# Hybrid decoder layer: three mixers over input and memory, then mixture-of-experts

A Trainium2 kernel in raw Bass, and a series of changes to it. Each change is traced through the code, then its result is given.

ACT and the DVE normalise the input and the memory, PE transposes them for `hT` and `memT`, and numbered units 0 to 34 project, gate and attend through four PSUM banks. PE, ACT and the DVE follow the same list `walk`; PE raises `unit_ps` once per unit, and the engine that evacuates a unit of the walk raises `unit_act` or `unit_dve`. The value and memory projections in units 8, 9, 12 and 13 split each operand into a high float32r part, written by ACT, and a low part, written by the DVE, and PE sums three products. Early buffers share SBUF with the four 24 KB expert slots of the ring and with the region at `o_A`, so SP's weight loads wait on `unit_ps` and later counters. The expert phase then runs pairs of experts in octets, and PE scatters their outputs into the `ACC` banks.

## The inputs

The reference program's inputs, by name, type and shape:

~~~text
x: float32 [1, 256, 1024]
mem: float32 [1, 256, 1024]
norm_mix_g: float32 [1, 1024]
norm_mem_g: float32 [1, 1024]
w_in: float32 [1, 1024, 2304]
conv_w: float32 [1, 4, 256]
conv_b: float32 [1, 256]
w_rgate: float32 [1, 4, 64, 64]
b_rgate: float32 [1, 256]
w_igate: float32 [1, 4, 64, 64]
b_igate: float32 [1, 256]
lru_lambda: float32 [1, 256]
w_mem_kv: float32 [1, 1024, 512]
q_norm_g: float32 [1, 64]
k_norm_g: float32 [1, 64]
g_out_sb: float32 [1, 512]
g_out_rg: float32 [1, 256]
g_out_ca: float32 [1, 256]
w_out: float32 [1, 1024, 1024]
norm_ffn_g: float32 [1, 1024]
w_router: float32 [1, 1024, 64]
router_bias: float32 [1, 64]
w_gate_e: float32 [1, 64, 1024, 256]
w_up_e: float32 [1, 64, 1024, 256]
w_down_e: float32 [1, 64, 256, 1024]
w_gate_sh: float32 [1, 1024, 256]
w_up_sh: float32 [1, 1024, 256]
w_down_sh: float32 [1, 256, 1024]
~~~

## The kernel

This version passes the check below. Parts that the changes do not touch are left out, as marked.

~~~python
import concourse.bass as bass
from concourse import mybir
from contextlib import ExitStack
def hybrid_decoder_layer(
    nc: bass.Bass,
    x, mem, norm_mix_g, norm_mem_g, w_in, conv_w, conv_b, w_rgate, b_rgate, w_igate, b_igate, lru_lambda,
    w_mem_kv, q_norm_g, k_norm_g, g_out_sb, g_out_rg, g_out_ca, w_out, norm_ffn_g, w_router, router_bias,
    w_gate_e, w_up_e, w_down_e, w_gate_sh, w_up_sh, w_down_sh, out,
):
    F32, F32R, BF16, I32 = mybir.dt.float32, mybir.dt.float32r, mybir.dt.bfloat16, mybir.dt.int32
    ALU = mybir.AluOpType
    ACT = mybir.ActivationFunctionType
    AX = mybir.AxisListType
    P = 128
    _, SEQ, D = x.shape
    NT = SEQ // P
    KD = D // P
    HD = 64
    SB, RG, CA = 512, 256, 256
    SB_HEADS, CA_HEADS = SB // HD, CA // HD
    NE, GROUPS, DE = w_router.shape[2], 8, w_gate_e.shape[3]
    EG = NE // GROUPS
    KH = DE // P
    SLOTS = 64
    PAIRS = NE // 2
    EPS = 1e-6
    HUGE = 3.0e38
    SCALE = HD ** -0.5
    RING = 4
    KB = 1024
# ... lines 31 to 36 left out
    def at(name, offset, shape, dt=F32):
        return nc.alloc_sbuf_tensor_at(name, shape, dt, offset=offset)
    class Space:
        def __init__(self, offset):
            self.offset = offset
        def __call__(self, name, shape, dt=F32):
            t = at(name, self.offset, shape, dt)
            n = 1
            for s in shape[1:]:
                n *= s
            self.offset += (n * (2 if dt == BF16 else 4) + 31) // 32 * 32
            return t
    ring_gu = [at(f"ring_gu{s}", o_ring + 24 * KB * s, [P, 2, KD, DE]) for s in range(RING)]
    ring_d = [at(f"ring_d{s}", o_ring + 24 * KB * s + 16 * KB, [P, KH, D]) for s in range(RING)]
    xn = at("xn", o_ring, [P, NT, D])
    memn = at("memn", o_ring + 8 * KB, [P, NT, D])
    x_in = at("x_in", o_ring + 24 * KB, [P, NT, D])
    hT = at("hT", o_ring + 48 * KB, [P, KD, SEQ])
    memT = at("memT", o_ring + 56 * KB, [P, KD, SEQ])
    hT_hi = at("hT_hi", o_ring + 16 * KB, [P, KD, SEQ], F32R)
    hT_lo = at("hT_lo", o_ring + 24 * KB, [P, KD, SEQ], F32R)
    wV_hi = at("wV_hi", o_ring + 32 * KB, [P, KD, 512], F32R)
    w_kv_hi = at("w_kv_hi", o_A, [P, KD, 512], F32R)
    memT_hi = at("memT_hi", o_A + 16 * KB, [P, KD, SEQ], F32R)
    memT_lo = at("memT_lo", o_A + 24 * KB, [P, KD, SEQ], F32R)
    w_kv_lo = at("w_kv_lo", o_ring + 72 * KB, [P, KD, 2 * CA], F32R)
    w_kv = at("w_kv", o_ring + 72 * KB, [P, KD, 2 * CA])
    ca_raw = at("ca_raw", o_ring + 64 * KB, [P, 2, NT, CA])
    ca_sq = at("ca_sq", o_ring + 68 * KB, [P, 2, NT, CA])
    mem_in = at("mem_in", o_ring + 88 * KB, [P, NT, D])
    wA = [at(f"wA{g}", o_A + 8 * KB * g, [P, KD, 256]) for g in range(4)]
    wo = at("wo", o_A, [P, KD, D])
    xg = [at(f"xg{b}", o_A + 16 * KB * b, [P, KD, 512]) for b in range(2)]
    s_sg = at("s_sg", o_A + 24 * KB, [P, NT, DE])
# ... lines 71 to 88 left out
    NZ = 3 * P
# ... lines 90 to 127 left out
    S = [rt(f"S{b}", [P, SEQ], F32R) for b in range(2)]
# ... lines 129 to 155 left out
    MIX, MEM, GOUT, CW, CB, BR, BI, LAM, QN, KN = 0, 8, 16, 24, 32, 34, 36, 38, 40, 41
    with ExitStack() as ctx:
        ps = ctx.enter_context(nc.psum_tensor("ps", [P, 8, 512], F32))
        U, T, Y, ACC = 0, 1, (2, 3), (4, 5, 6, 7)
# ... lines 160 to 172 left out
        ) = [ctx.enter_context(nc.semaphore(name)) for name in """
# ... lines 174 to 185 left out
        wA_loaded = [ctx.enter_context(nc.semaphore(f"wA_loaded{g}")) for g in range(4)]
        wR_loaded = [ctx.enter_context(nc.semaphore(f"wR_loaded{g}")) for g in range(3)]
        gu_loaded = [ctx.enter_context(nc.semaphore(f"gu_loaded{i}")) for i in range(RING)]
        d_loaded = [ctx.enter_context(nc.semaphore(f"d_loaded{i}")) for i in range(RING)]
# ... lines 190 to 193 left out
            ("unit", 4), ("split_w", 0), ("unit", 5), ("split_w", 1), ("unit", 6), ("unit", 7), ("memT", 0)]
        for i in range(1, 15):
            walk.append(("unit", 7 + i))
            if i <= 8:
                walk.append(("z", i - 1))
            if 3 <= i <= 10:
                walk.append(("t", i - 3))
            if 4 <= i <= 11:
                walk.append(("av", i - 4))
            walk += {1: [("split_a", 1)], 2: [("split_w", 2)], 3: [("split_w", 3)], 5: [("log1p", 0)], 7: [("ca_square", 0)], 8: [("ca_norm", 0)], 9: [("conv", 0)],
                     11: [("gelu", 0)]}.get(i, [])
        rg_cols = {14: (0, 0), 15: (0, P), 16: (1, 0), 17: (1, P)}
        SUMS = (26, 33, 34)
        projections = [(g, t, half) for gs, ts in (((0,), (0, 1)), ((1, 2), (0,)), ((1, 2), (1,)))
                       for g in gs for t in ts for half in range(2)]
        ACT_K, DVE_K = [0, 1, 4, 5], [2, 3, 6, 7]
        def freed(eng, n):
            count = owner[:n + 1].count(owner[n])
            eng.wait_ge(unit_act if owner[n] == "act" else unit_dve, count)
        def slot(j):
            return (j + 1) % RING
        def fills(it, j):
            return 4 * it + (j + 1) // RING + 1
        def load_expert(sp, n_slot, gate_src, up_src, down_src):
            sp.dma_start(ring_gu[n_slot][:, 0], gate_src.rearrange("(p k) n -> p k n", k=KD)).then_inc(gu_loaded[n_slot], 16)
            sp.dma_start(ring_gu[n_slot][:, 1], up_src.rearrange("(p k) n -> p k n", k=KD)).then_inc(gu_loaded[n_slot], 16)
            sp.dma_start(ring_d[n_slot][:], down_src.rearrange("(p k) n -> p k n", k=KH)).then_inc(d_loaded[n_slot], 16)
        @block.sync
        def _(sp):
            def cols(c, n):
                return w_in[0][:, c:c + n].rearrange("(k p) n -> p k n", p=P)
            sp.dma_start(x_in[:], x[0].rearrange("(t p) d -> p t d", p=P)).then_inc(x_loaded, 16)
            def rows(v, n):
                return v.rearrange("(a p) -> a p", a=n)
# ... lines 228 to 235 left out
                    sp.dma_start(vecs[QN + i:QN + i + 1, half * HD:(half + 1) * HD], rows(v, 1)).then_inc(vec_loaded, 16)
            for g in range(4):
                sp.dma_start(wA[g][:], cols(256 * g, 256)).then_inc(wA_loaded[g], 16)
            sp.dma_start(mem_in[:], mem[0].rearrange("(t p) d -> p t d", p=P)).then_inc(mem_loaded, 16)
            sp.dma_start(wV[:], cols(2 * SB, SB)).then_inc(wV_loaded, 16)
            for g in (2, 0, 1):
                if g == 0:
                    sp.dma_start(w_kv[:], w_mem_kv[0].rearrange("(k p) n -> p k n", p=P)).then_inc(kv_loaded, 16)
                sp.dma_start(wR[g][:], cols(3 * SB + 256 * g, 256)).then_inc(wR_loaded[g], 16)
            sp.wait_ge(unit_ps, 10)
            load_expert(sp, 1, w_gate_e[0, 0], w_up_e[0, 0], w_down_e[0, 0])
            sp.wait_ge(unit_ps, 14)
            sp.dma_start(wo[:], w_out[0].rearrange("(k p) n -> p k n", p=P)).then_inc(wo_loaded, 16)
            sp.wait_ge(o_ps, SB_HEADS)
            load_expert(sp, 0, w_gate_sh[0], w_up_sh[0], w_down_sh[0])
            sp.wait_ge(unit_ps, 20)
            for e in (1, 2):
                load_expert(sp, slot(e), w_gate_e[0, e], w_up_e[0, e], w_down_e[0, e])
            sp.wait_ge(s_down_ps, 1)
            load_expert(sp, slot(3), w_gate_e[0, 3], w_up_e[0, 3], w_down_e[0, 3])
            sp.wait_ge(cum_dve, 1)
            with sp.Fori(0, (NE - 4) // 4) as i:
                for half in range(2):
                    p = 2 * i + half
                    done = nc.sync.value_load(cum[0:1, bass.ds(2 * p + 2, 1)], min_val=0, max_val=NE)
                    sp.wait_ge(ov_gu_ps, 2 * done + 1)
                    sp.wait_ge(gu_ps, 2 * p + 2)
                    for side in range(2):
                        e = 4 * i + 2 * half + side + 4
# ... lines 265 to 279 left out
        def _(pool):
            chain = [0]
            def link(ins):
                chain[0] += 1
                ins.then_inc(pool_chain, 1)
                pool.wait_ge(pool_chain, chain[0])
            def diagonal(t, value_off, cmp, lo, n):
                return pool.affine_select(out=t, in_=t, compare_op=cmp, fill=value_off, base=lo, pattern=[[-1, n]],
                                          channel_multiplier=1)
# ... lines 289 to 325 left out
            pool.tensor_tensor(y_sq[:, 0, :], y_sq[:, 0, :], y_sq[:, 1, :], ALU.add).then_inc(ysum_pool, 1)
            pool.wait_ge(unit_ps, 26)
            pool.dma_start(g_ffn[:], norm_ffn_g[0].partition_broadcast(P)).then_inc(gffn_loaded, 16)
            for k in (4, 6):
# ... lines 330 to 333 left out
            link(pool.memset(ylo[:].bitcast(F32), 0.0))
            pool.memset(S[1][:].bitcast(F32), 0.0).then_inc(zeroed, 1)
        @block.scalar
        def _(act):
            chain = [0]
            def link(ins):
                chain[0] += 1
                ins.then_inc(act_chain, 1)
                act.wait_ge(act_chain, chain[0])
            def squares(src, col, n0):
                for t in range(NT):
                    if n0 + t:
                        act.wait_ge(ssq_act, n0 + t)
                    nc.scalar.activation(ca_sq[:].rearrange("p a t c -> p (a t c)"), src[:, t, :], ACT.Square,
                                         accum_out=stat[:, col + t:col + t + 1]).then_inc(ssq_act, 1)
            def root(col, n):
                act.wait_ge(xn_dve, n)
                nc.scalar.activation(stat[:, col + 2:col + 4], stat[:, col + 2:col + 4], ACT.Sqrt).then_inc(std_act, 1)
# ... lines 352 to 356 left out
            root(0, 1)
            for w, t in ((w_rgate, wg_r), (w_igate, wg_i)):
                wv = w[0].rearrange("(j two) c d -> two c j d", two=2)
                for half in range(2):
                    act.dma_start(t[half * HD:(half + 1) * HD], wv[half]).then_inc(wg_loaded, 16)
            act.wait_ge(vec_dve, 1)
            for k in ACT_K:
                act.wait_ge(xT_ps, k // 2 + 1)
                nc.scalar.mul(hT[:, k, :], ps[:, 4 + k // 2, k % 2 * SEQ:(k % 2 + 1) * SEQ], vec[:, MIX + k:MIX + k + 1]).then_inc(xT_act, 1)
            act.wait_ge(lam_dve, 1)
            nc.scalar.activation(lam[:, 1, :], lam[:, 0, :], ACT.Exp).then_inc(lam_act, 1)
            def evac(n):
                act.wait_ge(unit_ps, n + 1)
                b = ps[:, n % 4, :]
                if n < 8:
                    nc.scalar.copy(qk[:, n, :], b[:, 0:SEQ]).then_inc(unit_act, 1)
                elif n < 10:
                    nc.scalar.copy(v_sb[:, n - 8, :], b).then_inc(unit_act, 1)
                elif n < 12:
                    nc.scalar.copy(ca_raw[:, 0, n - 10, :], b[:, 0:CA]).then_inc(unit_act, 1)
                elif n < 14:
                    link(nc.scalar.copy(v_ca[:, n - 12, :], b[:, CA:2 * CA]))
                    nc.scalar.copy(ca_raw[:, 1, n - 12, :], b[:, 0:CA]).then_inc(unit_act, 1)
                elif n < 16:
                    nc.scalar.copy(xpad[:, n - 14, 3:3 + SEQ], b[:, 0:SEQ]).then_inc(unit_act, 1)
                elif n < 18:
                    nc.scalar.copy(gate[:, n - 16, :], b[:, 0:SEQ]).then_inc(unit_act, 1)
                else:
                    dst, bias = (rg_r, BR) if n == 20 else (rg_i, BI)
                    link(nc.scalar.activation(dst[:, 0, :], b[:, 0:SEQ], ACT.Sigmoid, bias=vec[:, bias:bias + 1]))
                    nc.scalar.activation(dst[:, 1, :], b[:, SEQ:2 * SEQ], ACT.Sigmoid,
                                         bias=vec[:, bias + 1:bias + 2]).then_inc(unit_act, 1)
            def evac_x2T(t):
                act.wait_ge(x2T_ps, 2 * t + 1)
                nc.scalar.copy(xn2T[:, 0:4, t * P:(t + 1) * P],
                               ps[:, 2 * t, :].rearrange("p (k q) -> p k q", k=4)).then_inc(x2T_act, 1)
            def split_a(i):
                if i:
                    act.wait_ge(unit_ps, 8)
                    act.wait_ge(memT_act, KD // 2)
                    act.wait_ge(memT_dve, KD // 2)
                else:
                    act.wait_ge(xT_act, KD // 2)
                    act.wait_ge(xT_dve, KD // 2)
                nc.scalar.copy((hT_hi, memT_hi)[i][:], (hT, memT)[i][:]).then_inc(ahi_act, 1)
            def split_w(i):
                act.wait_ge((wV_loaded, kv_loaded)[i // 2], 16)
                c = slice(i % 2 * 4, i % 2 * 4 + 4)
                nc.scalar.copy((wV_hi, w_kv_hi)[i // 2][:, c, :], (wV, w_kv)[i // 2][:, c, :]).then_inc(whi_act, 1)
            split_a(0)
            def square_and_gain(k):
                nc.scalar.activation(y_sq[:, k, :], yT[:, k, :], ACT.Square).then_inc(ysq_act, 1)
                nc.scalar.mul(yT[:, k, :], yT[:, k, :], vec[:, GOUT + k:GOUT + k + 1]).then_inc(yg_act, 1)
            for kind, n in walk:
                if kind == "unit" and owner[n] == "act":
                    evac(n)
                elif kind == "split_a":
                    split_a(n)
                elif kind == "split_w":
                    split_w(n)
                elif kind == "mem_norm":
                    act.wait_ge(mem_loaded, 16)
                    squares(mem_in, 4, 2)
                    root(4, 4)
                elif kind == "memT":
                    for k in ACT_K:
                        act.wait_ge(memT_ps, k // 2 + 1)
                        nc.scalar.mul(memT[:, k, :], ps[:, 4 + k // 2, k % 2 * SEQ:(k % 2 + 1) * SEQ],
                                      vec[:, MEM + k:MEM + k + 1]).then_inc(memT_act, 1)
                elif kind == "z":
                    act.wait_ge(z_ps, n + 1)
                    if n >= 2:
                        act.wait_ge(wT_ps, n - 1)
# ... lines 430 to 432 left out
                elif kind == "t":
                    act.wait_ge(wT_ps, n + 1)
                    nc.scalar.copy(wT[n % 2][:], ps[:, 6, 0:NZ]).then_inc(wT_act, 1)
                elif kind == "ca_norm":
                    act.wait_ge(ca_ss_dve, 1)
                    nc.scalar.activation(ca_rs[:], ca_rs[:], ACT.Sqrt).then_inc(ca_rt_act, 1)
                elif kind == "gelu":
                    act.wait_ge(unit_ps, 18)
                    for k in range(3):
                        act.wait_ge(yT_dve, k + 1)
# ... lines 443 to 453 left out
            for h in range(CA_HEADS):
                act.wait_ge(camax_dve, h + 1)
                if h >= 2:
                    act.wait_ge(unit_ps, 27 + h - 2 + 1)
                for t in range(NT):
                    ins = nc.scalar.activation(ca_p[h % 2][:, t, :], ps[:, (22 + h) % 4, t * SEQ:(t + 1) * SEQ], ACT.Exp,
# ... lines 460 to 467 left out
            for g in range(3):
                if g:
                    for i in range(2):
                        act.wait_ge(yrg_dve if g == 1 else oca_dve, i + 1)
                        square_and_gain(2 + 2 * g + i)
                freed(act, SUMS[g])
# ... lines 474 to 532 left out
        def _(dve):
            chain = [0]
            def link(ins):
                chain[0] += 1
                ins.then_inc(dve_chain, 1)
                dve.wait_ge(dve_chain, chain[0])
            def mean_eps(col, n_ssq):
                dve.wait_ge(ssq_act, n_ssq)
                nc.vector.tensor_scalar(stat[:, col + 2:col + 4], stat[:, col:col + 2], 1.0 / D, EPS, ALU.mult,
                                        ALU.add).then_inc(xn_dve, 1)
            def scale_rows(src, dst, col, n_std):
                dve.wait_ge(std_act, n_std)
                link(nc.vector.reciprocal(stat[:, col + 2:col + 4], stat[:, col + 2:col + 4]))
                for t in range(NT):
                    nc.vector.tensor_scalar(dst[:, t, :], src[:, t, :], stat[:, col + 2 + t:col + 3 + t], None,
                                            ALU.mult).then_inc(xn_dve, 1)
# ... lines 549 to 553 left out
            for k in DVE_K:
                dve.wait_ge(xT_ps, k // 2 + 1)
                nc.vector.tensor_scalar(hT[:, k, :], ps[:, 4 + k // 2, k % 2 * SEQ:(k % 2 + 1) * SEQ], vec[:, MIX + k:MIX + k + 1], None,
                                        ALU.mult).then_inc(xT_dve, 1)
            link(nc.vector.tensor_scalar(lam[:, 2, :], vec[:, LAM:LAM + 2], -1.0, None, ALU.mult))
            nc.vector.tensor_tensor(lam[:, 0, :], vec[:, LAM:LAM + 2], lam[:, 2, :], ALU.min).then_inc(lam_dve, 1)
            def log1p():
                dve.wait_ge(lam_act, 1)
                e = lam[:, 1, :]
# ... lines 563 to 574 left out
                link(nc.vector.tensor_tensor(lam[:, 6, :], lam[:, 6, :], lam[:, 5, :], ALU.add))
                nc.vector.tensor_scalar(lam[:, 7, :], lam[:, 6, :], -8.0, None, ALU.mult).then_inc(lam_dve, 1)
            def evac(n):
                dve.wait_ge(unit_ps, n + 1)
                b = ps[:, n % 4, :]
                if n < 8:
                    dst, src = qk[:, n, :], b[:, 0:SEQ]
                elif n < 10:
                    dst, src = v_sb[:, n - 8, :], b
                elif n < 12:
                    dst, src = ca_raw[:, 0, n - 10, :], b[:, 0:CA]
                elif n < 14:
                    link(nc.vector.tensor_copy(v_ca[:, n - 12, :], b[:, CA:2 * CA]))
                    dst, src = ca_raw[:, 1, n - 12, :], b[:, 0:CA]
                elif n < 16:
                    dst, src = xpad[:, n - 14, 3:3 + SEQ], b[:, 0:SEQ]
                elif n < 18:
                    dst, src = gate[:, n - 16, :], b[:, 0:SEQ]
                else:
                    j = n - 18
                    nc.vector.tensor_scalar(qkca[:, 2 * j:2 * j + 2, :], b.rearrange("p (c q) -> p c q", c=2),
                                            vec[:, QN + j:QN + j + 1], None, ALU.mult).then_inc(unit_dve, 1)
                    return
                nc.vector.tensor_copy(dst, src).then_inc(unit_dve, 1)
            def split_a(i):
                dve.wait_ge(ahi_act, i + 1)
                nc.vector.tensor_tensor((hT_lo, memT_lo)[i][:], (hT, memT)[i][:], (hT_hi, memT_hi)[i][:].bitcast(F32),
                                        ALU.subtract).then_inc(alo_dve, 1)
            def split_w(i):
                dve.wait_ge(whi_act, i + 1)
                c = slice(i % 2 * 4, i % 2 * 4 + 4)
                nc.vector.tensor_tensor((wV_lo, w_kv_lo)[i // 2][:, c, :], (wV, w_kv)[i // 2][:, c, :],
                                        (wV_hi, w_kv_hi)[i // 2][:, c, :].bitcast(F32), ALU.subtract).then_inc(wlo_dve, 1)
            split_a(0)
            def conv():
                freed(dve, 14)
                freed(dve, 15)
                for c in range(2):
                    link(nc.vector.tensor_scalar(xc[:, c, :], xpad[:, c, 3:3 + SEQ], vec[:, CW + 6 + c:CW + 7 + c],
                                                 vec[:, CB + c:CB + c + 1], ALU.mult, ALU.add))
                    for tap in range(3):
                        ins = nc.vector.scalar_tensor_tensor(xc[:, c, :], xpad[:, c, tap:tap + SEQ],
                                                             vec[:, CW + 2 * tap + c:CW + 2 * tap + c + 1], xc[:, c, :],
                                                             ALU.mult, ALU.add)
                        if tap < 2:
                            link(ins)
                        else:
                            ins.then_inc(conv_dve, 1)
            def gelu_argument():
                freed(dve, 16)
                freed(dve, 17)
                link(nc.vector.tensor_tensor(rg_g[:], gate[:], gate[:], ALU.mult))
                link(nc.vector.tensor_scalar(rg_g[:], rg_g[:], 0.044715, 1.0, ALU.mult, ALU.add))
                nc.vector.tensor_tensor(rg_g[:], rg_g[:], gate[:], ALU.mult).then_inc(gelu_dve, 1)
            for kind, n in walk:
                if kind == "unit" and owner[n] == "dve":
                    evac(n)
                elif kind == "split_a":
                    split_a(n)
                elif kind == "split_w":
                    split_w(n)
                elif kind == "mem_norm":
                    mean_eps(4, 4)
                    scale_rows(mem_in, memn, 4, 2)
                elif kind == "memT":
                    for k in DVE_K:
                        dve.wait_ge(memT_ps, k // 2 + 1)
                        nc.vector.tensor_scalar(memT[:, k, :], ps[:, 4 + k // 2, k % 2 * SEQ:(k % 2 + 1) * SEQ],
                                                vec[:, MEM + k:MEM + k + 1], None, ALU.mult).then_inc(memT_dve, 1)
                elif kind == "z":
                    if n == 0:
                        dve.wait_ge(zeroed, 1)
                    dve.wait_ge(mask_pool, 4 * n + 4)
                    b = n % 2
# ... lines 649 to 682 left out
            def ca_max(h):
                dve.wait_ge(unit_ps, 23 + h)
                link(nc.vector.reduce_max(mx[:, :, h], ps[:, (22 + h) % 4, :].rearrange("p (t m) -> p t m", t=NT), AX.X))
                nc.vector.tensor_scalar(mx[:, :, h], mx[:, :, h], -SCALE, None, ALU.mult).then_inc(camax_dve, 1)
            def ca_norm(h):
                b = h % 2
                freed(dve, 22 + h)
                sums = stat[:, 8 + 2 * b:10 + 2 * b]
                link(nc.vector.reciprocal(sums, sums))
                for t in range(NT):
                    nc.vector.tensor_scalar(ca_p[b][:, t, :], ca_p[b][:, t, :], stat[:, 8 + 2 * b + t:9 + 2 * b + t],
                                            None, ALU.mult).then_inc(cap_dve, 1)
            def ca_evac(h):
                dve.wait_ge(unit_ps, 28 + h)
                if h == 2:
                    dve.wait_ge(oca_ps, 1)
                if h == 3:
                    dve.wait_ge(unit_ps, 32)
                nc.vector.tensor_copy(ca_pT[h % 2][:], ps[:, (27 + h) % 4, :].rearrange("p (m q) -> p m q", m=2)).then_inc(unit_dve, 1)
            def ca_result(j):
                dve.wait_ge(unit_ps, 32 + j)
                nc.vector.tensor_copy(yT[:, 6 + j, :], ps[:, (31 + j) % 4, 0:SEQ]).then_inc(oca_dve, 1)
            def mean_square(g, width):
                dve.wait_ge(unit_ps, SUMS[g] + 1)
                nc.vector.tensor_scalar(g_rs[:, g, :], ps[:, SUMS[g] % 4, 0:NT], 1.0 / width, EPS, ALU.mult,
                                        ALU.add).then_inc(unit_dve, 1)
# ... lines 709 to 763 left out
            def evac_x2T(t):
                dve.wait_ge(x2T_ps, 2 * t + 2)
                nc.vector.tensor_copy(xn2T[:, 4:8, t * P:(t + 1) * P],
                                      ps[:, 2 * t + 1, :].rearrange("p (k q) -> p k q", k=4)).then_inc(x2T_dve, 1)
# ... lines 768 to 790 left out
            def shared_hidden(t):
                dve.wait_ge(s_sg_act, t + 1)
                nc.vector.tensor_tensor(s_h[:, t].rearrange("q k p -> q p k"), s_sg[:, t, :].rearrange("q (p k) -> q p k", k=KH),
                                        ps[:, t, DE:2 * DE].rearrange("q (p k) -> q p k", k=KH), ALU.mult).then_inc(s_h_dve, 1)
# ... lines 795 to 812 left out
            def build_pick(o, buf):
                for t in range(NT):
                    nc.vector.tensor_tensor(
                        pick[buf][:, t, :].rearrange("p (e s) -> p e s", s=SLOTS),
                        iota1[:, 0:SLOTS].unsqueeze(1).to_broadcast([P, 8, SLOTS]),
                        posm[:, t, bass.ds(8 * o, 8)].unsqueeze(2).to_broadcast([P, 8, SLOTS]),
                        ALU.is_equal).then_inc(pick_dve, 1)
# ... lines 820 to 843 left out
            def slot_gates(dst, sem, sides=(0, 1)):
                for part, side in enumerate(sides):
                    rws = slice(part * SLOTS, (part + 1) * SLOTS)
                    nc.vector.reduce_sum(dst[rws], ps[rws, T, SEQ + side:SEQ + side + 3:2], AX.X).then_inc(sem, 1)
            def hidden(dst, sem):
                nc.vector.tensor_tensor(dst[:].rearrange("q k p -> q p k"), e_sg[:].rearrange("q (p k) -> q p k", k=KH),
                                        ps[:, U, DE:2 * DE].rearrange("q (p k) -> q p k", k=KH), ALU.mult).then_inc(sem, 1)
            def hidden_T(sem):
                nc.vector.tensor_copy(e_hT[:], ps[:, U, 0:2 * P].rearrange("p (k t) -> p k t", k=KH)).then_inc(sem, 1)
            def overflow(p):
                c0 = nc.vector.value_load(cum[0:1, bass.ds(2 * p, 1)], min_val=0, max_val=NE)
                c2 = nc.vector.value_load(cum[0:1, bass.ds(2 * p + 2, 1)], min_val=0, max_val=NE)
                with nc.vector.If(c2 > c0):
                    c1 = nc.vector.value_load(cum[0:1, bass.ds(2 * p + 1, 1)], min_val=0, max_val=NE)
                    for side, lo, hi in ((0, c0, c1), (1, c1, c2)):
                        with nc.vector.If(hi > lo):
                            with nc.vector.Fori(lo, hi) as j:
                                overflow_item(2 * p + side, side, j, j - lo)
# ... lines 862 to 884 left out
            def octets(it, gather_last):
                for j in range(8):
# ... lines 887 to 898 left out
                    hidden_T(hTs_dve)
                    dve.wait_ge(S_act, p + 2)
                    slot_gates(gslot[:, j % 2:j % 2 + 1], gslot_dve)
                    dve.wait_ge(gslot_dve, 2 * p + 2)
                    for half in range(2):
                        dve.wait_ge(yhi_act, 2 * p + half + 2)
                        c = slice(half * 512, (half + 1) * 512)
                        nc.vector.scalar_tensor_tensor(ylo[:, c], ps[:, Y[half], :], gslot[:, j % 2:j % 2 + 1],
                                                       yhi[:, c].bitcast(F32), ALU.mult, ALU.subtract).then_inc(ylo_dve, 1)
            dve.sem_inc(hTs_dve, 1)
            dve.sem_inc(ylo_dve, 1)
# ... lines 910 to 918 left out
        def _(pe):
# ... lines 920 to 922 left out
            nc.tensor.transpose(ps[:, 3, 0:42], vecs[:], ident[0:42, 0:42]).then_inc(vec_ps, 1)
            def transposes(src, b0, sem):
                for k in range(KD):
                    for t in range(NT):
                        c = (k % 2) * SEQ + t * P
                        last = nc.tensor.transpose(ps[:, b0 + k // 2, c:c + P], src(t, k), ident[:])
                    if k % 2:
                        last.then_inc(sem, 1)
            pe.wait_ge(xn_dve, 3)
            transposes(lambda t, k: xn[:, t, k * P:(k + 1) * P], 4, xT_ps)
            def unit(n):
# ... lines 934 to 936 left out
                if n < 8 or 14 <= n < 18:
# ... lines 938 to 940 left out
                    else:
                        g, c = rg_cols[n]
                        pe.wait_ge(wR_loaded[g], 16)
                        w = wR[g]
                    for k in range(KD):
                        if n == 0:
                            if k in ACT_K:
                                pe.wait_ge(xT_act, ACT_K.index(k) + 1)
                            else:
                                pe.wait_ge(xT_dve, DVE_K.index(k) + 1)
                        last = mm(b[:, 0:SEQ], w[:, k, c:c + P], hT[:, k, :], start=k == 0, stop=k == KD - 1)
                elif n < 14:
                    if n in (10, 11):
                        pe.wait_ge(wR_loaded[2], 16)
                        c = (n - 10) * P
                        for k in range(KD):
                            last = mm(b[:, 0:CA], hT[:, k, c:c + P], wR[2][:, k, :], start=k == 0, stop=k == KD - 1)
                    else:
                        i, c = (0, (n - 8) * P) if n < 10 else (1, (n - 12) * P)
                        a_hi, a_lo, w_hi, w_lo = ((hT_hi, hT_lo, wV_hi, wV_lo), (memT_hi, memT_lo, w_kv_hi, w_kv_lo))[i]
                        pe.wait_ge(alo_dve, i + 1)
                        for k in range(KD):
                            if k % 4 == 0:
                                pe.wait_ge(wlo_dve, 2 * i + k // 4 + 1)
                            for m, (a, w) in enumerate(((a_hi, w_hi), (a_lo, w_hi), (a_hi, w_lo))):
                                last = mm(b, a[:, k, c:c + P], w[:, k, :], start=k == 0 and m == 0,
                                          stop=k == KD - 1 and m == 2)
                elif n < 20:
                    pe.wait_ge(ca_rs_dve, 1)
                    for m in range(2):
                        for t in range(NT):
                            c = m * SEQ + t * P
                            last = nc.tensor.transpose(b[:, c:c + P], ca_raw[:, n - 18, t, m * P:(m + 1) * P], ident[:])
                elif n < 22:
                    pe.wait_ge(conv_dve, 2)
                    pe.wait_ge(wg_loaded, 64)
# ... lines 977 to 994 left out
                elif n < 31:
                    h = n - 27
                    pe.wait_ge(cap_dve, 2 * h + 2)
                    for m in range(2):
                        for t in range(NT):
                            c = m * SEQ + t * P
                            last = nc.tensor.transpose(b[:, c:c + P], ca_p[h % 2][:, t, m * P:(m + 1) * P], ident[:])
                last.then_inc(unit_ps, 1)
            for kind, n in walk:
                if kind == "unit":
# ... lines 1005 to 1008 left out
                elif kind == "z":
                    if n == 0:
                        freed(pe, 6)
                        freed(pe, 7)
                        pe.wait_ge(memT_act, KD // 2)
                        pe.wait_ge(memT_dve, KD // 2)
                    if n >= 2:
                        pe.wait_ge(bc_act, 2 * n - 2)
                    rws = slice(n % 2 * HD, (n % 2 + 1) * HD)
                    q, k = qk[rws, n // 2, :], qk[rws, 4 + n // 2, :]
                    mm(ps[:, 4 + n % 2, 0:P], q[:, 0:P], k[:, 0:P], start=True, stop=True)
                    mm(ps[:, 4 + n % 2, P:NZ], q[:, P:SEQ], k, start=True, stop=True).then_inc(z_ps, 1)
                elif kind == "t":
                    if n >= 1:
# ... lines 1023 to 1084 left out
            def transpose_xn2(t):
                pe.wait_ge(xn_dve, 8 + 2 * t)
                for k in range(KD):
                    last = nc.tensor.transpose(ps[:, 2 * t + k // 4, k % 4 * P:(k % 4 + 1) * P], xn2[:, t, k, :], ident[:])
                    if k % 4 == 3:
                        last.then_inc(x2T_ps, 1)
            def router(t):
                pe.wait_ge(x2T_act, t + 1)
                pe.wait_ge(x2T_dve, t + 1)
                for k in range(KD):
                    last = mm(ps[:, 4 + t, 0:NE], xn2T[:, k, t * P:(t + 1) * P], w_rt[:, k, :],
                              start=k == 0, stop=k == KD - 1)
                last.then_inc(rt_ps, 1)
            def shared_gate_up(t, chunks=range(KD)):
                for k in chunks:
                    last = mm(ps[:, t, :], xn2T[:, k, t * P:(t + 1) * P], ring_gu[0][:, :, k, :],
                              start=k == 0, stop=k == KD - 1)
                if k == KD - 1:
                    last.then_inc(s_gu_ps, 1)
            def shared_transpose(t):
                pe.wait_ge(s_h_dve, t + 1)
                for kk in range(KH):
                    c = kk * SEQ + t * P
                    last = nc.tensor.transpose(ps[:, 2, c:c + P], s_h[:, t, kk, :], ident[:])
                return last
# ... lines 1110 to 1123 left out
            mm(pb[:, 2 * NE:3 * NE], ones_b[:], picked[:, 0, :], start=True, stop=False)
            mm(pb[:, 2 * NE:3 * NE], ones_b[:], picked[:, 1, :], start=False, stop=True).then_inc(count_ps, 1)
            shared_transpose(1).then_inc(s_hT_ps, 1)
            pe.wait_ge(d_loaded[0], 16)
# ... lines 1128 to 1136 left out
            def gather_chunk(k, buf, bank):
                for i, (part, t) in enumerate(((xhi, 0), (xhi, 1), (xlo, 0), (xlo, 1))):
                    last = mm(ps[:, bank, :], part[:, t, k, :], pick[buf][:, t, :], start=i == 0, stop=i == 3)
                last.then_inc(gather_ps, 1)
            pe.wait_ge(split_dve, 2)
            pe.wait_ge(pick_dve, 2)
            pe.wait_ge(cum_dve, 1)
            for k in range(KD):
                if k >= 2:
                    pe.wait_ge(xg_act if k % 2 == 0 else xg_dve, k // 2)
                gather_chunk(k, 0, Y[k % 2])
            def gate_up(rows_a, rows_b, na, nb, sem, gathered=None):
                for k in range(KD):
                    if gathered is not None:
                        pe.wait_ge(xg_act if k % 2 == 0 else xg_dve, gathered + (k // 2 + 1))
                    for side, (lhs, n) in enumerate(((rows_a, na), (rows_b, nb))):
                        last = mm(ps[side * SLOTS:(side + 1) * SLOTS, U, :], lhs(k), ring_gu[n][:, :, k, :],
                                  start=k == 0, stop=k == KD - 1)
                last.then_inc(sem, 2)
            def hidden_T(h, sem):
                for kk in range(KH):
                    last = nc.tensor.transpose(ps[:, U, kk * P:(kk + 1) * P], h[:, kk, :], ident[:])
                last.then_inc(sem, 1)
            def slots_T(picks, gate_cols, sem):
                for t in range(NT):
                    nc.tensor.transpose(ps[:, T, t * P:(t + 1) * P], picks(t).bitcast(F32), ident[:])
                for t in range(NT):
                    last = mm(ps[:, T, SEQ:SEQ + 4], picks(t), gate_cols(t), start=t == 0, stop=t == NT - 1)
                last.then_inc(sem, 1)
            def down(na, nb, sem):
                for half in range(2):
                    for kk in range(KH):
                        for side, n in enumerate((na, nb)):
                            last = mm(ps[side * SLOTS:(side + 1) * SLOTS, Y[half], :],
                                      e_hT[:, kk, side * SLOTS:(side + 1) * SLOTS],
                                      ring_d[n][:, kk, half * 512:(half + 1) * 512], start=kk == 0, stop=kk == KH - 1)
                    last.then_inc(sem, 1)
            def scatter(to_token, hi, lo, sem, final=False):
                for t in range(NT):
                    for half in range(2):
                        for i, y in enumerate((hi, lo)):
                            last = mm(ps[:, ACC[2 * t + half], :], to_token[:, t * P:(t + 1) * P],
                                      y[:, half * 512:(half + 1) * 512], start=False, stop=final and i == 1,
                                      skip_group_check=True)
                        if final:
                            last.then_inc(sem, 1)
                if not final:
                    last.then_inc(sem, 1)
            def overflow_item(p, j, n, d_fill):
                pe.wait_ge(ov_pick_dve, 2 * j + 2)
# ... lines 1187 to 1203 left out
                pe.wait_ge(ov_yhi_act, 2 * j + 2)
                pe.wait_ge(ov_ylo_dve, 2 * j + 2)
                pe.wait_ge(ov_S_act, j + 1)
                scatter(ov_S, yhi, ylo, ov_scatter_ps)
            def octets(it, gather_last):
                for j in range(8):
                    p, o, q, ob = 8 * it + j, 2 * it + j // 4, j % 4, j // 4
                    na, nb = slot(2 * j), slot(2 * j + 1)
                    more = ob == 0 or gather_last
                    def scatter_before():
                        pe.wait_ge(yhi_act, 2 * p + 1)
                        pe.wait_ge(ylo_dve, 2 * p + 1)
                        pe.wait_ge(S_act, p + 1)
                        if j == 0:
                            pe.wait_ge(zeroed, 2)
                        scatter(S[(j + 1) % 2], yhi, ylo, scatter_ps)
                    early = False
                    if early:
                        scatter_before()
                    pe.wait_ge(gu_loaded[na], 32 * fills(it, 2 * j))
                    pe.wait_ge(gu_loaded[nb], 32 * fills(it, 2 * j + 1))
                    pe.wait_ge(hTs_dve, p + 1)
                    c = 2 * q * SLOTS
                    gate_up(lambda k: xg[ob][:, k, c:c + SLOTS], lambda k: xg[ob][:, k, c + SLOTS:c + 2 * SLOTS],
                            na, nb, gu_ps, 4 * o if q == 0 else None)
                    if not early:
                        scatter_before()
                    c0 = nc.tensor.value_load(cum[0:1, bass.ds(2 * p, 1)], min_val=0, max_val=NE)
                    c2 = nc.tensor.value_load(cum[0:1, bass.ds(2 * p + 2, 1)], min_val=0, max_val=NE)
                    with nc.tensor.If(c2 > c0):
                        c1 = nc.tensor.value_load(cum[0:1, bass.ds(2 * p + 1, 1)], min_val=0, max_val=NE)
                        for side, (lo, hi) in enumerate(((c0, c1), (c1, c2))):
                            with nc.tensor.If(hi > lo):
                                with nc.tensor.Fori(lo, hi) as item:
                                    overflow_item(p, item, (na, nb)[side], 16 * fills(it, 2 * j + side))
                    if more:
# ... lines 1240 to 1247 left out
                    slots_T(lambda t: pick[ob][:, t, c:c + 2 * SLOTS], lambda t: gates2[:, t, bass.ds(p, 1), :], pt_ps)
                    pe.wait_ge(d_loaded[na], 16 * fills(it, 2 * j))
                    pe.wait_ge(d_loaded[nb], 16 * fills(it, 2 * j + 1))
                    pe.wait_ge(hTs_dve, p + 2)
                    if more:
                        pe.wait_ge(xg_act, 4 * (o + 1) + q + 1)
                        pe.wait_ge(xg_dve, 4 * (o + 1) + q + 1)
                    down(na, nb, y_ps)
            pe.sem_inc(pt_ps, 1)
# ... lines 1257 to 1260 left out
            octets(PAIRS // 8 - 1, False)
            pe.wait_ge(yhi_act, 2 * PAIRS + 1)
            pe.wait_ge(ylo_dve, 2 * PAIRS + 1)
            pe.wait_ge(S_act, PAIRS + 1)
            scatter(S[(PAIRS + 1) % 2], yhi, ylo, last_ps, final=True)
_INS = ['x', 'mem', 'norm_mix_g', 'norm_mem_g', 'w_in', 'conv_w', 'conv_b', 'w_rgate', 'b_rgate', 'w_igate', 'b_igate',
        'lru_lambda', 'w_mem_kv', 'q_norm_g', 'k_norm_g', 'g_out_sb', 'g_out_rg', 'g_out_ca', 'w_out', 'norm_ffn_g',
        'w_router', 'router_bias', 'w_gate_e', 'w_up_e', 'w_down_e', 'w_gate_sh', 'w_up_sh', 'w_down_sh']
def kernel(**inputs):
# ... lines 1270 to 1275 left out
    for name in _INS:
        a = _np.ascontiguousarray(inputs[name])
        arrays[f"in_{name}"] = a
        args.append(nc.dram_tensor(f"in_{name}", a.shape, _mybir.dt.from_np(a.dtype), kind="ExternalInput").ap())
    o = nc.dram_tensor("out_0", inputs["x"].shape, _mybir.dt.float32, kind="ExternalOutput").ap()
# ... lines 1281 to 1284 left out
~~~

## The check

Each version is built for the chip and then run in the instruction-level simulator with its race detector on. The run must end, and the outputs must be finite and agree with the reference within bounds. A version can fail by a data race (a PSUM bank conflict among them), a semaphore race, a deadlock, NaN or inf, wrong values, a read of memory that it has not written, or a refusal by the build. The simulator fills memory that was never written with NaN and refuses most reads of bytes that still belong to an earlier tile.

## Change 1, to the kernel above

~~~diff
--- before.py
+++ after.py
@@ -242,10 +242,10 @@
                 if g == 0:
                     sp.dma_start(w_kv[:], w_mem_kv[0].rearrange("(k p) n -> p k n", p=P)).then_inc(kv_loaded, 16)
                 sp.dma_start(wR[g][:], cols(3 * SB + 256 * g, 256)).then_inc(wR_loaded[g], 16)
-            sp.wait_ge(unit_ps, 10)
+            sp.wait_ge(unit_ps, 8)
+            sp.dma_start(wo[:], w_out[0].rearrange("(k p) n -> p k n", p=P)).then_inc(wo_loaded, 16)
+            sp.wait_ge(xT_ps, 4)
             load_expert(sp, 1, w_gate_e[0, 0], w_up_e[0, 0], w_down_e[0, 0])
-            sp.wait_ge(unit_ps, 14)
-            sp.dma_start(wo[:], w_out[0].rearrange("(k p) n -> p k n", p=P)).then_inc(wo_loaded, 16)
             sp.wait_ge(o_ps, SB_HEADS)
             load_expert(sp, 0, w_gate_sh[0], w_up_sh[0], w_down_sh[0])
             sp.wait_ge(unit_ps, 20)
@@ -363,6 +363,9 @@
             for k in ACT_K:
                 act.wait_ge(xT_ps, k // 2 + 1)
                 nc.scalar.mul(hT[:, k, :], ps[:, 4 + k // 2, k % 2 * SEQ:(k % 2 + 1) * SEQ], vec[:, MIX + k:MIX + k + 1]).then_inc(xT_act, 1)
+            act.wait_ge(mem_loaded, 16)
+            squares(mem_in, 4, 2)
+            root(4, 4)
             act.wait_ge(lam_dve, 1)
             nc.scalar.activation(lam[:, 1, :], lam[:, 0, :], ACT.Exp).then_inc(lam_act, 1)
             def evac(n):
~~~

The change issues the `wo` load behind `unit_ps` 8 and the slot-1 `load_expert` behind `xT_ps` 4, and adds a `mem_in` `squares` and `root(4, 4)` on ACT before `split_a(0)`. Two things are to be checked: whether both loads land only after the last reads of `hT_lo`, `wV_hi`, `w_kv_hi`, `memT_hi` and `memT_lo`, and whether `xn_dve` reaches 4 without needing ACT work placed behind `root(4, 4)`.

`hT_lo` (24 to 32 KB of the ring) and `wV_hi` (32 to 48 KB) lie in slot 1 and are read by units 8 and 9. `wo` covers `w_kv_hi`, `memT_hi` and `memT_lo`, read by units 12 and 13. Both loads now issue at `unit_ps` 8, since unit 0 already needs `xT_ps` 4, so neither waits for those reads. That is a fault, but the reads stand behind `pe.wait_ge(alo_dve, i + 1)`.

`root(4, 4)` waits for `xn_dve` 4. The input's norm brings 3, the count in `pe.wait_ge(xn_dve, 3)`; the fourth comes from `mean_eps(4, 4)` in the DVE's `mem_norm` branch. In front of its walk the DVE calls `split_a(0)`, which waits for `ahi_act` 1. ACT raises `ahi_act` first in its own `split_a(0)`, which now stands behind `root(4, 4)`.

ACT waits for the DVE and the DVE for ACT. `alo_dve` stays 0, so unit 8 and its reads never start. The repeated squares and `Sqrt` in ACT's walk also lie behind this circle.

Verdict: it deadlocks.

Result: the version deadlocked.

~~~text
DeadlockException: Deadlock detected!
simulate(): machine quiescent with 25 timeline(s) still parked — deadlock:
  core 0 I-10595: parked on DeviceAcquire { device: Engine { engine: Activation, component: WAIT_STAGE }, role: OTHER, parts: DeviceParts { mask: 65535, mode: 0 } }
  core 0 I-1858: parked on SemWait { wait: SyncWait { sync_type: semaphore, id: 208, ant_name: Some("ahi_act"), wait_mode: sem_ge_imm, wait_value: Some(1), wait_reg: None }, receive_overhead_ns: 7 }
  core 0 I-1860: parked on DeviceAcquire { device: Engine { engine: DVE, component: WAIT_STAGE }, role: OTHER, parts: DeviceParts { mask: 65535, mode: 0 } }
  core 0 I-1862: parked on DeviceAcquire { device: Engine { engine: DVE, component: WAIT_STAGE }, role: OTHER, parts: DeviceParts { mask: 65535, mode: 0 } }
[cut]
~~~

## Change 2, to the kernel above

~~~diff
--- before.py
+++ after.py
@@ -53,12 +53,9 @@
     x_in = at("x_in", o_ring + 24 * KB, [P, NT, D])
     hT = at("hT", o_ring + 48 * KB, [P, KD, SEQ])
     memT = at("memT", o_ring + 56 * KB, [P, KD, SEQ])
-    hT_hi = at("hT_hi", o_ring + 16 * KB, [P, KD, SEQ], F32R)
-    hT_lo = at("hT_lo", o_ring + 24 * KB, [P, KD, SEQ], F32R)
-    wV_hi = at("wV_hi", o_ring + 32 * KB, [P, KD, 512], F32R)
-    w_kv_hi = at("w_kv_hi", o_A, [P, KD, 512], F32R)
-    memT_hi = at("memT_hi", o_A + 16 * KB, [P, KD, SEQ], F32R)
-    memT_lo = at("memT_lo", o_A + 24 * KB, [P, KD, SEQ], F32R)
+    a_hi = at("a_hi", o_ring + 16 * KB, [P, KD, SEQ], F32R)
+    a_lo = at("a_lo", o_ring + 24 * KB, [P, KD, SEQ], F32R)
+    w_hi = at("w_hi", o_ring + 32 * KB, [P, KD, 512], F32R)
     w_kv_lo = at("w_kv_lo", o_ring + 72 * KB, [P, KD, 2 * CA], F32R)
     w_kv = at("w_kv", o_ring + 72 * KB, [P, KD, 2 * CA])
     ca_raw = at("ca_raw", o_ring + 64 * KB, [P, 2, NT, CA])
@@ -200,7 +197,7 @@
                 walk.append(("t", i - 3))
             if 4 <= i <= 11:
                 walk.append(("av", i - 4))
-            walk += {1: [("split_a", 1)], 2: [("split_w", 2)], 3: [("split_w", 3)], 5: [("log1p", 0)], 7: [("ca_square", 0)], 8: [("ca_norm", 0)], 9: [("conv", 0)],
+            walk += {2: [("log1p", 0)], 3: [("split_a", 1), ("split_w", 2)], 4: [("split_w", 3)], 7: [("ca_square", 0)], 8: [("ca_norm", 0)], 9: [("conv", 0)],
                      11: [("gelu", 0)]}.get(i, [])
         rg_cols = {14: (0, 0), 15: (0, P), 16: (1, 0), 17: (1, P)}
         SUMS = (26, 33, 34)
@@ -242,10 +239,10 @@
                 if g == 0:
                     sp.dma_start(w_kv[:], w_mem_kv[0].rearrange("(k p) n -> p k n", p=P)).then_inc(kv_loaded, 16)
                 sp.dma_start(wR[g][:], cols(3 * SB + 256 * g, 256)).then_inc(wR_loaded[g], 16)
-            sp.wait_ge(unit_ps, 10)
+            sp.wait_ge(unit_ps, 8)
+            sp.dma_start(wo[:], w_out[0].rearrange("(k p) n -> p k n", p=P)).then_inc(wo_loaded, 16)
+            sp.wait_ge(unit_ps, 14)
             load_expert(sp, 1, w_gate_e[0, 0], w_up_e[0, 0], w_down_e[0, 0])
-            sp.wait_ge(unit_ps, 14)
-            sp.dma_start(wo[:], w_out[0].rearrange("(k p) n -> p k n", p=P)).then_inc(wo_loaded, 16)
             sp.wait_ge(o_ps, SB_HEADS)
             load_expert(sp, 0, w_gate_sh[0], w_up_sh[0], w_down_sh[0])
             sp.wait_ge(unit_ps, 20)
@@ -392,17 +389,19 @@
                                ps[:, 2 * t, :].rearrange("p (k q) -> p k q", k=4)).then_inc(x2T_act, 1)
             def split_a(i):
                 if i:
-                    act.wait_ge(unit_ps, 8)
+                    act.wait_ge(unit_ps, 10)
                     act.wait_ge(memT_act, KD // 2)
                     act.wait_ge(memT_dve, KD // 2)
                 else:
                     act.wait_ge(xT_act, KD // 2)
                     act.wait_ge(xT_dve, KD // 2)
-                nc.scalar.copy((hT_hi, memT_hi)[i][:], (hT, memT)[i][:]).then_inc(ahi_act, 1)
+                nc.scalar.copy(a_hi[:], (hT, memT)[i][:]).then_inc(ahi_act, 1)
             def split_w(i):
                 act.wait_ge((wV_loaded, kv_loaded)[i // 2], 16)
+                if i >= 2:
+                    act.wait_ge(unit_ps, 10)
                 c = slice(i % 2 * 4, i % 2 * 4 + 4)
-                nc.scalar.copy((wV_hi, w_kv_hi)[i // 2][:, c, :], (wV, w_kv)[i // 2][:, c, :]).then_inc(whi_act, 1)
+                nc.scalar.copy(w_hi[:, c, :], (wV, w_kv)[i // 2][:, c, :]).then_inc(whi_act, 1)
             split_a(0)
             def square_and_gain(k):
                 nc.scalar.activation(y_sq[:, k, :], yT[:, k, :], ACT.Square).then_inc(ysq_act, 1)
@@ -598,13 +597,12 @@
                 nc.vector.tensor_copy(dst, src).then_inc(unit_dve, 1)
             def split_a(i):
                 dve.wait_ge(ahi_act, i + 1)
-                nc.vector.tensor_tensor((hT_lo, memT_lo)[i][:], (hT, memT)[i][:], (hT_hi, memT_hi)[i][:].bitcast(F32),
-                                        ALU.subtract).then_inc(alo_dve, 1)
+                nc.vector.tensor_tensor(a_lo[:], (hT, memT)[i][:], a_hi[:].bitcast(F32), ALU.subtract).then_inc(alo_dve, 1)
             def split_w(i):
                 dve.wait_ge(whi_act, i + 1)
                 c = slice(i % 2 * 4, i % 2 * 4 + 4)
                 nc.vector.tensor_tensor((wV_lo, w_kv_lo)[i // 2][:, c, :], (wV, w_kv)[i // 2][:, c, :],
-                                        (wV_hi, w_kv_hi)[i // 2][:, c, :].bitcast(F32), ALU.subtract).then_inc(wlo_dve, 1)
+                                        w_hi[:, c, :].bitcast(F32), ALU.subtract).then_inc(wlo_dve, 1)
             split_a(0)
             def conv():
                 freed(dve, 14)
@@ -956,8 +954,7 @@
                         for k in range(KD):
                             last = mm(b[:, 0:CA], hT[:, k, c:c + P], wR[2][:, k, :], start=k == 0, stop=k == KD - 1)
                     else:
-                        i, c = (0, (n - 8) * P) if n < 10 else (1, (n - 12) * P)
-                        a_hi, a_lo, w_hi, w_lo = ((hT_hi, hT_lo, wV_hi, wV_lo), (memT_hi, memT_lo, w_kv_hi, w_kv_lo))[i]
+                        i, c, w_lo = (0, (n - 8) * P, wV_lo) if n < 10 else (1, (n - 12) * P, w_kv_lo)
                         pe.wait_ge(alo_dve, i + 1)
                         for k in range(KD):
                             if k % 4 == 0:
@@ -1217,7 +1214,7 @@
                         if j == 0:
                             pe.wait_ge(zeroed, 2)
                         scatter(S[(j + 1) % 2], yhi, ylo, scatter_ps)
-                    early = False
+                    early = j == 7 and not gather_last
                     if early:
                         scatter_before()
                     pe.wait_ge(gu_loaded[na], 32 * fills(it, 2 * j))
~~~

The change shares `a_hi`, `a_lo` and `w_hi` between both split projections, moves the second splits later, reorders the `wo` and slot-1 loads, and scatters early in one octet step. Two things are to be checked: whether `a_hi`, `a_lo` and `w_hi` are rewritten, by splits or by `load_expert`, only after their last reads, and whether every `wA` read is complete when `wo` loads behind `unit_ps` 8.

Slot 1 spans 24 to 48 KB of the ring and holds `a_lo` and `w_hi`; `a_hi`, at 16 KB, is in slot 0. Unit 8 waits for `alo_dve` 1 and `wlo_dve` 1 and 2, so `unit_ps` 10 covers the first splits' DVE reads as well as PE's. ACT's `split_a(1)` and `split_w(2)` wait for that 10, and the DVE rewrites `a_lo` after `ahi_act` 2. They follow unit 10 in the walk, so 10 is reached without them. They precede unit 12, which waits for `alo_dve` 2 and `wlo_dve` 3 and 4. Count 14 thus covers every split and read before slot 1 loads; slot 0 follows on SP.

Four `wA` of 256 columns make eight units of 128. Units 8 to 17 use other weights, so units 0 to 7 are the readers. The Trainium skill's page "TensorE: Matmul & The Clock Gate" states that matmuls complete in program order, so `unit_ps` 8 closes all eight. No split buffer remains under `wo`. The early scatter keeps its waits and writes `ACC`, not bank `U`.

Verdict: it passes the check.

Result: the version passed the check.

## Change 3, on top of change 2

~~~diff
--- before.py
+++ after.py
@@ -948,20 +948,16 @@
                                 pe.wait_ge(xT_dve, DVE_K.index(k) + 1)
                         last = mm(b[:, 0:SEQ], w[:, k, c:c + P], hT[:, k, :], start=k == 0, stop=k == KD - 1)
                 elif n < 14:
-                    if n in (10, 11):
-                        pe.wait_ge(wR_loaded[2], 16)
-                        c = (n - 10) * P
-                        for k in range(KD):
-                            last = mm(b[:, 0:CA], hT[:, k, c:c + P], wR[2][:, k, :], start=k == 0, stop=k == KD - 1)
-                    else:
-                        i, c, w_lo = (0, (n - 8) * P, wV_lo) if n < 10 else (1, (n - 12) * P, w_kv_lo)
-                        pe.wait_ge(alo_dve, i + 1)
-                        for k in range(KD):
-                            if k % 4 == 0:
-                                pe.wait_ge(wlo_dve, 2 * i + k // 4 + 1)
-                            for m, (a, w) in enumerate(((a_hi, w_hi), (a_lo, w_hi), (a_hi, w_lo))):
-                                last = mm(b, a[:, k, c:c + P], w[:, k, :], start=k == 0 and m == 0,
-                                          stop=k == KD - 1 and m == 2)
+                    first, act_T, w, out_n, loaded = (
+                        (8, hT, wV, SB, wV_loaded) if n < 10 else
+                        (10, hT, wR[2], CA, wR_loaded[2]) if n < 12 else (12, memT, w_kv, 2 * CA, kv_loaded))
+                    pe.wait_ge(loaded, 16)
+                    if n >= 12:
+                        pe.wait_ge(memT_act, KD // 2)
+                        pe.wait_ge(memT_dve, KD // 2)
+                    c = (n - first) * P
+                    for k in range(KD):
+                        last = mm(b[:, 0:out_n], act_T[:, k, c:c + P], w[:, k, :], start=k == 0, stop=k == KD - 1)
                 elif n < 20:
                     pe.wait_ge(ca_rs_dve, 1)
                     for m in range(2):
@@ -1207,24 +1203,18 @@
                     p, o, q, ob = 8 * it + j, 2 * it + j // 4, j % 4, j // 4
                     na, nb = slot(2 * j), slot(2 * j + 1)
                     more = ob == 0 or gather_last
-                    def scatter_before():
-                        pe.wait_ge(yhi_act, 2 * p + 1)
-                        pe.wait_ge(ylo_dve, 2 * p + 1)
-                        pe.wait_ge(S_act, p + 1)
-                        if j == 0:
-                            pe.wait_ge(zeroed, 2)
-                        scatter(S[(j + 1) % 2], yhi, ylo, scatter_ps)
-                    early = j == 7 and not gather_last
-                    if early:
-                        scatter_before()
                     pe.wait_ge(gu_loaded[na], 32 * fills(it, 2 * j))
                     pe.wait_ge(gu_loaded[nb], 32 * fills(it, 2 * j + 1))
                     pe.wait_ge(hTs_dve, p + 1)
                     c = 2 * q * SLOTS
                     gate_up(lambda k: xg[ob][:, k, c:c + SLOTS], lambda k: xg[ob][:, k, c + SLOTS:c + 2 * SLOTS],
                             na, nb, gu_ps, 4 * o if q == 0 else None)
-                    if not early:
-                        scatter_before()
+                    pe.wait_ge(yhi_act, 2 * p + 1)
+                    pe.wait_ge(ylo_dve, 2 * p + 1)
+                    pe.wait_ge(S_act, p + 1)
+                    if j == 0:
+                        pe.wait_ge(zeroed, 2)
+                    scatter(S[(j + 1) % 2], yhi, ylo, scatter_ps)
                     c0 = nc.tensor.value_load(cum[0:1, bass.ds(2 * p, 1)], min_val=0, max_val=NE)
                     c2 = nc.tensor.value_load(cum[0:1, bass.ds(2 * p + 2, 1)], min_val=0, max_val=NE)
                     with nc.tensor.If(c2 > c0):
~~~

The change makes units 8 to 13 one-product projections over `hT`, `memT`, `wV`, `wR[2]` and `w_kv`, keeps the splits running, and drops the early scatter. Two things are to be checked: whether `wV` and `w_kv` hold the full weights whenever PE reads them while `split_w` writes `wV_lo` and `w_kv_lo`, and whether `unit_ps` still orders all split accesses to `a_hi`, `a_lo` and `w_hi` before those bytes are reused.

The DVE's `split_w` subtracts `w_hi` from the weights. `w_kv_lo` and `w_kv` both lie at `o_ring + 72 * KB`, and `wV_lo` overlays `wV` in the same way, in lines left out, so each split replaces weights by remainders. In the version it starts from, PE read these weights only as `w_hi` and `w_lo`, after `wlo_dve`. Now unit 8 reads `wV` after `pe.wait_ge(loaded, 16)`, which the DMA alone satisfies.

The DVE's `split_w(0)` stands after unit 4 in the walk and waits only for `whi_act` 1. PE waits for no `wlo_dve` and the DVE for no unit that reads `wV`, so the write of `wV_lo` and the read of `wV` are unordered. A read after the write would multiply remainders. Units 12 and 13 read `w_kv` with no wait for `wlo_dve` either.

ACT's rewrite of `a_hi` still follows the DVE's read through `memT_dve` 4. Units 12 and 13, however, no longer carry `alo_dve` 2 and `wlo_dve` 4 into `unit_ps` 14, which guards slot 1 over `a_lo` and `w_hi`. That second fault needs count 14; unit 8 meets the race on `wV` first.

Verdict: it fails with a data race.

Result: the version failed with a data race.

~~~text
RaceCondition: Single-core race (core 0)
READ(wV_94) without proper synchronization with prior op WRITE(wV_lo_95) which is DVE instruction #19, but this READ is only synchronized with DVE instructions through #18.
Prior Instruction I-1863 : DVE TensorTensor wait:S[whi_act]>=1 out=[dt.float32r@wV_lo_95_set:[[4096, 128], [1, 2048]]] in=[dt.float32@wV_94_set:[[4096, 128], [1, 2048]], dt.float32@w_hi_64_set:[[4096, 128], [1, 2048]]] op=AluOpType.subtract  update:S[wlo_dve]++1
Current Instruction I-4990 :  PE Matmult wait:S[wV_loaded]>=16 out=[dt.float32@ps_set:[[4096, 128], [1, 512]]] in=[dt.float32@wV_94_set:[[4096, 128], [1, 512]], dt.float32@hT_60_set:[[2048, 128], [1, 128]]] start_tensor_calc=True stop_tensor_calc=False tile_size=(128, 128) tile_position=(0, 0) 
~~~

## Change 4, on top of change 2

~~~diff
--- before.py
+++ after.py
@@ -627,13 +627,6 @@
             for kind, n in walk:
                 if kind == "unit" and owner[n] == "dve":
                     evac(n)
-                elif kind == "split_a":
-                    split_a(n)
-                elif kind == "split_w":
-                    split_w(n)
-                elif kind == "mem_norm":
-                    mean_eps(4, 4)
-                    scale_rows(mem_in, memn, 4, 2)
                 elif kind == "memT":
                     for k in DVE_K:
                         dve.wait_ge(memT_ps, k // 2 + 1)
@@ -948,20 +941,16 @@
                                 pe.wait_ge(xT_dve, DVE_K.index(k) + 1)
                         last = mm(b[:, 0:SEQ], w[:, k, c:c + P], hT[:, k, :], start=k == 0, stop=k == KD - 1)
                 elif n < 14:
-                    if n in (10, 11):
-                        pe.wait_ge(wR_loaded[2], 16)
-                        c = (n - 10) * P
-                        for k in range(KD):
-                            last = mm(b[:, 0:CA], hT[:, k, c:c + P], wR[2][:, k, :], start=k == 0, stop=k == KD - 1)
-                    else:
-                        i, c, w_lo = (0, (n - 8) * P, wV_lo) if n < 10 else (1, (n - 12) * P, w_kv_lo)
-                        pe.wait_ge(alo_dve, i + 1)
-                        for k in range(KD):
-                            if k % 4 == 0:
-                                pe.wait_ge(wlo_dve, 2 * i + k // 4 + 1)
-                            for m, (a, w) in enumerate(((a_hi, w_hi), (a_lo, w_hi), (a_hi, w_lo))):
-                                last = mm(b, a[:, k, c:c + P], w[:, k, :], start=k == 0 and m == 0,
-                                          stop=k == KD - 1 and m == 2)
+                    first, act_T, w, out_n, loaded = (
+                        (8, hT, wV, SB, wV_loaded) if n < 10 else
+                        (10, hT, wR[2], CA, wR_loaded[2]) if n < 12 else (12, memT, w_kv, 2 * CA, kv_loaded))
+                    pe.wait_ge(loaded, 16)
+                    if n >= 12:
+                        pe.wait_ge(memT_act, KD // 2)
+                        pe.wait_ge(memT_dve, KD // 2)
+                    c = (n - first) * P
+                    for k in range(KD):
+                        last = mm(b[:, 0:out_n], act_T[:, k, c:c + P], w[:, k, :], start=k == 0, stop=k == KD - 1)
                 elif n < 20:
                     pe.wait_ge(ca_rs_dve, 1)
                     for m in range(2):
~~~

The change removes the `split_a`, `split_w` and `mem_norm` branches from the DVE walk and makes units 8 to 13 one-product projections over unsplit operands. Two things are to be checked: whether ACT's remaining writes of `a_hi` and `w_hi` are ordered before the slot-1 `load_expert` behind `unit_ps` 14, and whether `xn_dve` still reaches the counts that `root(4, 4)` and later waits need, with `memn` written.

ACT still runs `split_w(2)` and `split_w(3)`, which write `w_hi` at 32 to 48 KB, inside slot 1; `a_hi` is in slot 0. Units 12 and 13 no longer wait for `alo_dve` or `wlo_dve`, and their `memT_act` wait precedes these splits on ACT. `unit_ps` 14 therefore no longer carries ACT's last writes into the slot-1 load. This fault needs SP to pass 14.

`mean_eps(4, 4)` and `scale_rows(mem_in, memn, 4, 2)` raised `xn_dve` from 3 to 6 and wrote `memn`. With both gone the count stays 3, while ACT's `mem_norm` branch still calls `root(4, 4)`, a wait for 4.

No `mem_norm` appears in the walk from unit 4 on, so ACT parks before its `memT` and `memT_act` stays 0. PE's `z` step 0, right after unit 8, waits for `memT_act` 4, so `unit_ps` stays below 10 and SP never sees 14. The DVE stands in `memT` at k = 2, waiting for `memT_ps` 2 from transposes of the unwritten `memn`. Its `xn_dve` counts for `xn2` lie behind the walk, so nothing frees ACT.

Verdict: it deadlocks.

Result: the version deadlocked.

~~~text
DeadlockException: Deadlock detected!
simulate(): machine quiescent with 58 timeline(s) still parked — deadlock:
  core 0 I-10504: parked on DeviceAcquire { device: Engine { engine: Activation, component: WAIT_STAGE }, role: OTHER, parts: DeviceParts { mask: 65535, mode: 0 } }
  core 0 I-1860: parked on SemWait { wait: SyncWait { sync_type: semaphore, id: 121, ant_name: Some("memT_ps"), wait_mode: sem_ge_imm, wait_value: Some(2), wait_reg: None }, receive_overhead_ns: 7 }
  core 0 I-1862: parked on DeviceAcquire { device: Engine { engine: DVE, component: WAIT_STAGE }, role: OTHER, parts: DeviceParts { mask: 65535, mode: 0 } }
  core 0 I-1864: parked on DeviceAcquire { device: Engine { engine: DVE, component: WAIT_STAGE }, role: OTHER, parts: DeviceParts { mask: 65535, mode: 0 } }
[cut]
~~~
